# A change to a kernel

A Trainium2 kernel in raw Bass. Each change is traced through the code before it is run; then its result is given, and at the end why.

## The inputs

From the reference program:

~~~python
D_MODEL = 1024
BATCH = 1
SEQ = 256
DEPTH = 1
RMS_EPS = 1e-6
NEG_INF = -1e30
POOL_WIDTH = D_MODEL // 2
POOL_WINDOWS = (2, 4, 8, 16)
POOL_GROUPS = len(POOL_WINDOWS)
POOL_GW = POOL_WIDTH // POOL_GROUPS
RWKV_HEAD_DIM = 64
RWKV_WIDTH = D_MODEL // 2
RWKV_HEADS = RWKV_WIDTH // RWKV_HEAD_DIM
DECAY_LORA = 32
AAA_LORA = 32
GATE_LORA = 96
RWKV_GN_EPS = 64e-5
NSA_HEAD_DIM = 64
NSA_WIDTH = D_MODEL
NSA_HEADS = NSA_WIDTH // NSA_HEAD_DIM
NSA_KV_HEADS = 4
NSA_GROUP = NSA_HEADS // NSA_KV_HEADS
NSA_KV_WIDTH = NSA_KV_HEADS * NSA_HEAD_DIM
N_NSA_BRANCHES = 3
CMP_BLOCK = 32
CMP_STRIDE = 16
CMP_HIDDEN = 256
SLC_BLOCK = 64
N_SELECT = 8
WINDOW = 512
NSA_Q_BLOCK = 64
FORCE_BONUS = 1e3
N_BUCKETS = 32
MAX_EXACT = 16
MAX_DISTANCE = 128
N_BRANCHES = 3
POOL_COLS = POOL_WIDTH
RWKV_COLS = 3 * RWKV_WIDTH + DECAY_LORA + AAA_LORA + GATE_LORA
NSA_COLS = NSA_WIDTH + 2 * N_NSA_BRANCHES * NSA_KV_WIDTH + N_NSA_BRANCHES * NSA_HEADS
N_GROUPS = 4
EXPERTS_PER_GROUP = 8
~~~

The reference program's inputs, by name, type and shape:

~~~text
x: float32 [1, 256, 1024]
rel_bias: float32 [32, 16]
norm_mix: float32 [1, 1024]
w_in: float32 [1, 1024, 4816]
pool_w: float32 [1, 4, 128, 128]
pool_scale: float32 [1, 512]
rw_mu: float32 [1, 1696]
rw_w0: float32 [1, 512]
rw_w_up: float32 [1, 32, 512]
rw_a0: float32 [1, 512]
rw_a_up: float32 [1, 32, 512]
rw_g_up: float32 [1, 96, 512]
rw_k_k: float32 [1, 512]
rw_k_a: float32 [1, 512]
rw_r_k: float32 [1, 8, 64]
rw_gn_w: float32 [1, 512]
rw_gn_b: float32 [1, 512]
cmp_pos_k: float32 [1, 32, 64]
cmp_w1_k: float32 [1, 2048, 256]
cmp_w2_k: float32 [1, 256, 64]
cmp_pos_v: float32 [1, 32, 64]
cmp_w1_v: float32 [1, 2048, 256]
cmp_w2_v: float32 [1, 256, 64]
w_branch: float32 [1, 2048, 1024]
w_merge: float32 [1, 1024, 3072]
b_merge: float32 [1, 3072]
w_out: float32 [1, 1024, 1024]
norm_ffn: float32 [1, 1024]
w_router_grp: float32 [1, 1024, 4]
b_router_grp: float32 [1, 4]
w_router_exp: float32 [1, 1024, 32]
b_router_exp: float32 [1, 32]
w_exp_gate: float32 [1, 32, 1024, 256]
w_exp_up: float32 [1, 32, 1024, 256]
w_exp_down: float32 [1, 32, 256, 1024]
norm_final: float32 [1024]
~~~

## The kernel

This version passes the check below. Parts that the changes do not touch are left out, as marked.

~~~python
import math
from contextlib import ExitStack
import numpy as np
import concourse.bass as bass
from concourse import mybir
F32 = mybir.dt.float32
ALU = mybir.AluOpType
ACT = mybir.ActivationFunctionType
AXX = mybir.AxisListType.X
P = 128
D = 1024
S = 256
NT = S // P
# ... lines 14 to 17 left out
NH, NG = 16, 4
DH = 64
NCMP, CSTRIDE, CBLOCK = 15, 16, 32
# ... lines 21 to 44 left out
GANG = 4
NGANG = E // GANG
CAP = 32
GCH = 12
# ... lines 49 to 55 stand in the diff
BY_MERGE = (19, 20)
EARLY = BY_NSA + BY_RWKV + BY_BRANCH + BY_MERGE
ORDER = EARLY + tuple(range(FRING)) + (21,)
NSLOT = len(ORDER)
NWORK = 34 * S + 392
LOW = 8 * S + 296
def slot_of(c):
    return ORDER[c % NSLOT]
def uses_of(c):
    return c // NSLOT + 1 + (NFRONT // FRING if slot_of(c) < FRING else 0)
# ... lines 66 to 81 left out
def columns(parts):
    at, out = 0, {}
# ... lines 84 to 86 left out
    return out, at
PARAMS, NPARAMS = columns([
    ("lora_up", RW), ("g_up", RW), ("pool_w", PW), ("w2_k", 2 * DH), ("w2_v", 2 * DH),
    ("pos_k", 16), ("pos_v", 16), ("rel", NH),
    ("g_mix", 8), ("g_ffn", 8), ("mu", 14), ("w0", 4), ("a0", 4), ("k_k", 4), ("k_a", 4), ("r_k", 4),
    ("gn_w", 4), ("gn_b", 4), ("pool_scale", 4), ("b_merge", 24), ("b_router", NGRP + E)])
# ... lines 93 to 99 stand in the diff
NDEAD = 2 * SLOT
def t5_bucket(dist):
    n = np.maximum(dist, 0)
    nf = np.maximum(n, 1).astype(np.float32)
    large = 16 + (np.log(nf / np.float32(16)) / np.float32(math.log(8)) * np.float32(16)).astype(np.int32)
    return np.where(n < 16, n, np.minimum(large, NB - 1))
def constants():
    c = np.zeros((P, NCONSTS), np.float32)
    def put(name, a):
        lo, hi = CONSTS[name]
        c[:a.shape[0], lo:hi] = a.reshape(a.shape[0], hi - lo)
# ... lines 111 to 114 left out
    before, upto = sc < tc, sc <= tc
# ... lines 116 to 119 left out
    put("level", np.concatenate(level, 1) * 1.0)
    dist = np.arange(384) - P
    put("onehot", np.concatenate([(np.arange(NB)[:, None] == t5_bucket(dist)[None, :]) * -1.0,
# ... lines 123 to 128 stand in the diff
    put("neghalf", np.full((P, 8), -0.5))
    put("falling", np.broadcast_to(E - np.arange(E), (P, E)) * 1.0)
    return c
def build_layer(nc, x, params, consts, front, experts, g_final, out, bias_rows):
    ctx = ExitStack()
    with ctx:
# ... lines 135 to 138 left out
        def like(ap, shape):
            return ap.to_broadcast(shape)
# ... lines 141 to 144 left out
        dead = table[:, LATE_CONSTS:LATE_CONSTS + NDEAD]
# ... lines 146 to 167 left out
        def cn(name, rows=P):
            lo, hi = CONSTS[name]
            return con[0:rows, lo:hi]
        ident = cn("ident")
# ... lines 172 to 198 left out
        probT = tokf[:, 1024:2048].rearrange("p (b n) -> p b n", b=2)
        xf = xcmp[:, :, :, :].rearrange("p b j n -> p (b j n)")
# ... lines 201 to 211 stand in the diff
        merged = arbk[:, 8:16, :]
        macc = t2[:, 0:2, :]
# ... lines 214 to 250 left out
        res, gspread, squared = [store(slot_of(NCHUNK - NSLOT + n)).rearrange("p (i d) -> p i d", i=2) for n in range(3)]
# ... lines 252 to 254 left out
        bank = [ctx.enter_context(nc.psum_tensor(f"bank{b}", [P, 512], F32)) for b in range(8)]
        total = [[bank[2], bank[6]], [bank[3], bank[7]]]
        loaded = [sem(f"slot_loaded{s}") for s in range(NSLOT)]
        taken = sem("chunks_taken")
        bank_full = [sem(f"bank_full{b}") for b in range(8)]
        bank_free = [sem(f"bank_free{b}") for b in range(8)]
        names = [
# ... lines 262 to 265 left out
            "k_ready", "v_ready", "u_ready", "gx_ready", "gelu_tanh", "decay_tanh", "rate_tanh", "kk_root",
            "hidT_ready", "cmp_kv_ready", "decay_exp", "cexp_ready", "cprobT_ready", "exp_ready", "probT_ready",
            "tok_ready", "w_ready", "rhs_ready", "xu_ready", "gn_ready", "gsig_ready", "router_exp",
            "gtanh_ready", "wselT_ready", "ghidT_ready",
# ... lines 270 to 276 stand in the diff
            "moe_ready", "member_ready", "crowd_ready", "sel_ready", "wsel_ready", "dense_chain", "gath_ready",
            "ghid_ready", "final_ready", "hT2_ready", "gains_ready", "gains_spread", "gfin_ready", "late_loaded1", "late_loaded2", "late_loaded3", "squared", "last_total", "last_in", "last_root", "front_gained", "front_scaled", "dve_chain"]
        q = {n: sem(n) for n in names}
        def ordinal():
            seen = {}
            def nth(b):
                seen[b] = seen.get(b, -1) + 1
                return seen[b]
            return nth
        plan = {}
        nth = ordinal()
        def hand(name, b):
            assert name not in plan
            plan[name] = (b, nth(b))
# ... lines 291 to 377 left out
        steps = iter(RWKV_STEPS[BEFORE:DURING])
# ... lines 379 to 387 stand in the diff
                hand_after(step)
# ... lines 389 to 406 left out
        def full(eng, name):
            b, n = plan[name]
            eng.wait_ge(bank_full[b], n + 1)
            return bank[b]
        def chainer(eng, own):
            count = {}
            def chain(ins, name=None, hold=True):
                name = name or own
                count[name] = count.get(name, 0) + 1
                ins.then_inc(q[name], 1)
                if hold:
                    eng.wait_ge(q[name], count[name])
# ... lines 419 to 422 left out
        def _(sp):
# ... lines 424 to 431 left out
            for s in range(1, FRING):
                if s == FRING // 2:
                    sp.dma_start(con[:, LEAD_CONSTS:], consts[:, LEAD_CONSTS:]).then_inc(q["small_loaded"], 16)
                    sp.dma_start(par[:, 0:LEAD_PARAMS], params[:, 0:LEAD_PARAMS]).then_inc(q["small_loaded"], 16)
                sp.dma_start(ring[:, s * SLOT:(s + 1) * SLOT], front[s]).then_inc(loaded[s], 16)
            sp.wait_ge(q["win_row"], 1)
            sp.dma_start(bias_rows, arbk[0:NH, 0:2, :].rearrange("p a b -> p (a b)")[:, 0:384])\
                .then_inc(q["win_stored"], 16)
            sp.wait_ge(q["win_stored"], 16)
            sp.dma_start(bias, bass.AP(bias_rows.tensor, 1, [[1, P], [384, NH], [1, 256]]))\
                .then_inc(q["win_ready"], 16)
            sp.dma_start(gchan, bass.AP(g_final.tensor, 0, [[KD, P], [1, KD]])).then_inc(q["gfin_loaded"], 16)
            with sp.Fori(1, NFRONT // FRING) as rnd:
                for s in range(FRING):
                    sp.wait_ge(taken, rnd * FRING + (s + 1 - FRING))
                    sp.dma_start(ring[:, s * SLOT:(s + 1) * SLOT], front[rnd * FRING + s]).then_inc(loaded[s], 16)
            for c in range(len(EARLY), NCHUNK - GANG):
                if c < NSLOT:
                    sp.wait_ge(taken, min(NFRONT, NFRONT - FRING + 1 + c - len(EARLY)))
                else:
                    sp.wait_ge(taken, NFRONT + 1 + c - NSLOT)
                sp.dma_start(store(slot_of(c)), experts[c // GCH, c % GCH]).then_inc(loaded[slot_of(c)], 16)
            for p, (f0, f1, lo, w) in enumerate(PIECES):
                for c in range(NCHUNK - GANG, NCHUNK):
                    if p == 0:
# ... lines 457 to 463 stand in the diff
            sp.wait_ge(q["stored"], 16 * NT)
        @block.tensor
        def _(pe):
            def begin(name):
                b, n = plan[name]
                if n:
                    pe.wait_ge(bank_free[b], n)
                return bank[b]
            def end(ins, name):
                ins.then_inc(bank_full[plan[name][0]], 1)
            def chunk(n):
                pe.wait_ge(loaded[n % FRING], 16 * (n // FRING + 1))
# ... lines 476 to 484 left out
            def mm(o, l, r, k, n):
                return first(pe.matmul(o, l, r, start=(k == 0), stop=(k == n - 1)))
# ... lines 487 to 507 left out
            def part(o, n, i, k, lo, cols, col):
# ... lines 509 to 578 left out
            pe.wait_ge(q["xcmp_ready"], 2)
            pe.wait_ge(q["zeroed"], 2)
            mlp = begin("mlp")
            for half in range(2):
                if half:
                    pe.wait_ge(q["pool_ready"], 1)
# ... lines 585 to 592 left out
                for j in range(8):
                    for b in range(2):
                        last = mm(mlp[64 * b:64 * b + 64, 0:256], xcmp[:, b, half * 8 + j, :], w[b][:, j, :], half * 8 + j, 16)
                for _ in range(1 + 2 * half):
                    pe_take()
            end(last, "mlp")
            project("q2", C_Q[2])
            project("q3", C_Q[3])
            pe.wait_ge(q["gelu_ready"], 1)
            o = begin("hidT")
            for f in range(2):
                last = first(pe.transpose(o[:, f * P:(f + 1) * P], gx[:, f * P:(f + 1) * P], ident))
            end(last, "hidT")
            project("ks", C_KS)
            pe.wait_ge(q["hidT_ready"], 1)
            w2k = pr("w2_k").rearrange("p (f v) -> p f v", f=2)
            w2v = pr("w2_v").rearrange("p (f v) -> p f v", f=2)
            o = begin("kcb")
            for p in range(2):
# ... lines 612 to 621 stand in the diff
                o = begin(f"bonus{n}")
                end(pe.matmul(o[:, :], cn("headsum"), mix[:, 4 + 2 * n:6 + 2 * n, :], start=True, stop=True), f"bonus{n}")
            def values(name, c, i):
                w = chunk(c).rearrange("p (k c) -> p k c", k=KD)
                o = bank[plan[name][0]] if i else begin(name)
# ... lines 627 to 631 left out
            def early(step):
# ... lines 633 to 635 left out
                ts = slice(i * P, (i + 1) * P)
# ... lines 637 to 693 left out
            def late(step):
# ... lines 695 to 697 left out
                ts = slice(i * P, (i + 1) * P)
# ... lines 699 to 757 left out
            def after(step):
# ... lines 759 to 763 left out
                elif kind == "local":
                    ybank = [begin(f"y{i}{p}") for p in range(2)]
                    for h in range(RH):
# ... lines 767 to 771 left out
                        for c in range(2):
                            rows = slice(64 * c, 64 * c + 64)
                            last = pe.matmul(ybank[p][rows, m * DH:(m + 1) * DH], amat[rows, h, 3, :],
                                             vrow[rows, h * DH:(h + 1) * DH], start=False, stop=False,
                                             skip_group_check=True)
                    last.then_inc(q["y_local"], 1)
            def turned(name, parts):
                o = begin(name)
                for b, part in enumerate(parts):
                    last = pe.transpose(o[:, b * P:(b + 1) * P], part, ident)
                end(last, name)
            def products(i, pair):
                obank = [begin(f"A{i}{pair}{p}") for p in range(2)]
                for mm_ in range(2):
                    m = 2 * pair + mm_
                    for j, left in enumerate((bf, kf)):
                        for c in range(2):
                            ts = slice(i * P + 64 * c, i * P + 64 * c + 64)
# ... lines 790 to 811 left out
            def weigh(g, u, o):
                pe.wait_ge(q["probT_ready"], g * 6 + u + 1)
                i = 0 if u < 2 else 1
                for b in range(2):
                    br, kb = (b, 0) if u < 2 else ((u - 2) // 2, b)
                    for p in range(2):
                        last = pe.matmul(o[64 * p:64 * p + 64, :].rearrange("p (h t) -> p h t", h=2)[:, :, i * P:(i + 1) * P],
# ... lines 819 to 833 stand in the diff
                for m in range(8):
                    g = m // 2
                    last = pe.matmul(o[:, 2 * m * nc_:2 * (m + 1) * nc_], qT[:, m, i * P:(i + 1) * P],
                                     kcb[:, :, g * NCMP:g * NCMP + nc_], start=True, stop=True)
                end(last, f"cs{i}")
# ... lines 839 to 853 left out
            def gate_matmuls(share):
                for x in share:
# ... lines 856 to 859 left out
                    if m == 1 and k == KD - 1:
                        end(last, f"mg{j}")
# ... lines 862 to 864 left out
            slot = iter(range(DURING - BEFORE))
# ... lines 866 to 885 stand in the diff
                share = gate_share(next(slot))
# ... lines 887 to 901 left out
            pe.wait_ge(q["nsa_ready"], NG)
# ... lines 903 to 980 left out
            pe.sem_inc(taken, owed[0] + 1)
# ... lines 982 to 984 left out
            def hold_residual(i, n):
                pe.wait_ge(bank_free[(2, 3)[i] + 4 * n], before_loop[(2, 3)[i] + 4 * n])
                pe.matmul(total[i][n][:, :], ident, tok[:, i, n * 512:(n + 1) * 512], start=True, stop=False,
                          skip_group_check=True).then_inc(q["residual_held"], 1)
            hold_residual(0, 0)
            for b in (0, 1):
                pe.wait_ge(bank_free[b], before_loop[b])
# ... lines 992 to 995 left out
            pe.matmul(o[:, E:3 * E], cn("ones"), like(member[:, 0:1, :], [P, 2, E]), start=False, stop=False,
                      skip_group_check=True)
            end(pe.matmul(o[:, 2 * E:3 * E], cn("ones"), member[:, 1, :], start=False, stop=True,
                          skip_group_check=True), "places")
            hold_residual(0, 1)
            pe.wait_ge(q["crowd_ready"], 1)
            most = pe.value_load(crowd[0:1, 0:1], min_val=0, max_val=S)
# ... lines 1003 to 1008 stand in the diff
                    pe.matmul(bank[n][:, :], cn("ones"), gdiag[:, n * 512:(n + 1) * 512], start=True, stop=True)\
                        .then_inc(q["gains_spread"], 1)
            def gathered_experts():
                def gate_up(gang, k):
                    w = weights(gang * GCH + k).rearrange("p (e n) -> p e n", e=GANG)
# ... lines 1014 to 1028 left out
                for j in (4, 5):
                    pe.wait_ge(bank_free[j], before_loop[j])
# ... lines 1031 to 1039 left out
                for gang in range(NGANG):
# ... lines 1041 to 1067 left out
                    def down_part(o, lo, w, fs=(0, 1), release=False):
                        for f in fs:
                            for e in range(GANG):
                                last = pe.matmul(o[CAP * e:CAP * (e + 1), 0:w], ghidT[:, f, CAP * e:CAP * (e + 1)],
                                                 down[e][:, f, lo:lo + w], start=(f == 0), stop=(f == 1))
                                if release and f and e < GANG - 1:
                                    last.then_inc(taken, 1)
                        if f:
                            last.then_inc(q["downed"], 1)
# ... lines 1077 to 1088 left out
                    else:
                        pe.wait_ge(q["gfin_ready"], 2)
                        def scatter_last(n, i):
                            pe.wait_ge(q["ydown_ready"], gang * 2 + n + 1)
# ... lines 1093 to 1110 stand in the diff
                for n in range(2):
                    hold_residual(1, n)
                pe.wait_ge(q["xn2_ready"], NT)
# ... lines 1114 to 1121 stand in the diff
                        for half in range(2):
                            pe.wait_ge(bank_free[4 + half], before_loop[4 + half] + 2 * r)
                            for kk in range(4):
                                k = 4 * half + kk
                                last = pe.transpose(bank[4 + half][:, kk * P:(kk + 1) * P], tok[:, i, k * P:(k + 1) * P], ident)
                            last.then_inc(bank_full[4 + half], 1)
                        pe.wait_ge(q["hT2_ready"], 2 * r + 2)
                        for e in range(GANG):
                            b = e % 2
                            pe.wait_ge(bank_free[b], before_loop[b] + 2 * r + e // 2)
# ... lines 1132 to 1135 left out
                        for half in range(2):
                            pe.wait_ge(q["ghid_ready"], 4 * r + 2 * half + 2)
                            pe.wait_ge(bank_free[4 + half], before_loop[4 + half] + 2 * r + 1)
# ... lines 1139 to 1152 left out
                    pe.sem_inc(taken, GCH)
                pe.sem_inc(q["scattered"], NT * len(LAST))
# ... lines 1155 to 1160 left out
        def _(pool):
            pool.memset(rawf[:, :], 0.0).then_inc(q["zeroed"], 1)
            pool.memset(xcmp[:, :, :, NG * NCMP:64], 0.0).then_inc(q["zeroed"], 1)
            pool.memset(state[:, 0, :, :], 0.0).then_inc(q["zeroed"], 1)
            pool.wait_ge(q["lead_loaded"], 32)
            def inverse_root(n, lo, hi):
                pool.wait_ge(q["rms_in"], n + 1)
                pool.tensor_tensor(stat[:, 8 + lo:8 + hi], stat[:, lo:hi], cn("neghalf")[:, lo:hi], ALU.pow)\
# ... lines 1169 to 1174 stand in the diff
                pool.wait_ge(q["amat_ready"], 4 * (i + 1))
                for n in range(1, 6):
# ... lines 1177 to 1185 left out
        def _(act):
            def copy(o, i_, scale=1.0):
                return act.activation(o, i_, ACT.Copy, scale=scale)
            def flat(o):
                return o[:, :].rearrange("p (a t) -> p a t", a=2)
            count = {}
            def give(ins, name, job):
                count[name] = count.get(name, 0) + 1
                ins.then_inc(q[name], 1)
                act.wait_ge(q[name], count[name])
                act.sem_inc(bank_free[plan[job][0]], 1)
# ... lines 1197 to 1202 left out
            for i, n in enumerate((0, 3)):
                act.wait_ge(q[f"x_loaded{i}"], 16)
                act.activation(t13[:, 4 * i:4 * i + 2, :].rearrange("p c t -> p (c t)"), tok[:, i, 512:D], ACT.Square,
                               scale=1.0 / 32.0, accum_out=stat[:, 20 + i:21 + i]).then_inc(q["x_squared"], 1)
# ... lines 1207 to 1236 left out
            for n in range(2):
                b0 = full(act, f"aup{n}")
                for m in range(2):
                    c = 2 * n + m
                    ins = act.activation(kf[:, c, :], b0[:, m * S:(m + 1) * S], ACT.Tanh, bias=halves[:, 4 + c:5 + c],
                                         scale=0.5)
# ... lines 1243 to 1250 left out
            act.wait_ge(q["kk_max"], 2)
            act.activation(t3[:, :, :], t3[:, :, :], ACT.Sqrt).then_inc(q["kk_root"], 1)
            act.wait_ge(q["log_ready"], 1)
            act.activation(t3[:, :, :], t2[:, :, :], ACT.Exp).then_inc(q["decay_exp"], 1)
            act.wait_ge(q["log_ready"], 2)
            act.activation(t1[:, :, :], t1[:, :, :], ACT.Exp).then_inc(q["decay_exp"], 1)
            act.activation(t2[:, :, :], t2[:, :, :], ACT.Exp, scale=-1.0).then_inc(q["decay_exp"], 1)
# ... lines 1258 to 1260 left out
            def keys(b, name):
# ... lines 1262 to 1266 left out
                give(ins, "k_ready", name)
            def values(b, name):
                b0 = full(act, name)
                give(copy(vtok[:, b, :, :], flat(b0)), "v_ready", name)
            queries(0)
            queries(1)
            b0 = full(act, "mlp")
            give(copy(gx, b0[:, 0:256]), "gx_ready", "mlp")
            act.wait_ge(q["gelu_in"], 1)
            act.activation(gy, gy, ACT.Tanh, scale=GELU_C).then_inc(q["gelu_tanh"], 1)
# ... lines 1277 to 1290 stand in the diff
                    return
                kind, i, which = step
# ... lines 1293 to 1326 left out
            def exps(g, u):
# ... lines 1328 to 1330 left out
                for b in range(nb):
                    pb = prob[:, n % 2, b * w:(b + 1) * w]
# ... lines 1333 to 1343 stand in the diff
                    for m in range(2):
                        c = 8 + 8 * (j % 3) + 2 * (j // 3) + m
                        ins = act.activation(gsig[j][:, m, :], b0[:, m * S:(m + 1) * S], ACT.Tanh,
                                             bias=halves[:, c:c + 1], scale=0.5)
                    give(ins, "gsig_ready", f"mg{j}")
            for s in range(BEFORE):
                early(RWKV_STEPS[s])
                late(RWKV_STEPS[s])
# ... lines 1352 to 1358 stand in the diff
            exps(0, 0)
            values(1, "vw")
            steps = iter(RWKV_STEPS[BEFORE:DURING])
            slot = iter(range(DURING - BEFORE))
            for n, (g, u) in enumerate(UNITS):
# ... lines 1364 to 1372 stand in the diff
                early(step)
                if n + 1 < len(UNITS):
                    exps(*UNITS[n + 1])
                b0 = full(act, f"pT{g}{u}")
                give(copy(probT[:, n % 2, :], b0[:, :]), "probT_ready", f"pT{g}{u}")
                late(step)
            gate_tanh(gates_done(DURING - BEFORE - 1))
            act.wait_ge(q["nsa_ready"], NG)
            act.dma_start(tok[:, :, :], x.rearrange("(i p) d -> p i d", p=P)).then_inc(q["x_again"], 16)
            def early_loads(slots):
                for s in slots:
                    c = ORDER.index(s)
                    act.dma_start(store(s), experts[c // GCH, c % GCH]).then_inc(loaded[s], 16)
# ... lines 1386 to 1401 left out
            act.activation(rt("ge"), rt("ge"), ACT.Exp).then_inc(q["router_exp"], 1)
            def second_weight():
                act.wait_ge(q["router_in"], 2)
                act.activation(rt("w2"), rt("w2"), ACT.Exp).then_inc(q["router_exp"], 1)
            act.wait_ge(q["crowd_ready"], 1)
            most = act.value_load(crowd[0:1, 0:1], min_val=0, max_val=S)
            def spread_gains():
# ... lines 1409 to 1414 stand in the diff
                act.wait_ge(q["last_total"], 1)
                act.activation(stat[:, i:i + 1], stat[:, 26 + 4 * i:27 + 4 * i], ACT.Sqrt, bias=stat[:, 18 + i:19 + i])\
                    .then_inc(q["last_root"], 1)
            def finish():
                act.wait_ge(q["front_gained"], NT)
                for i in range(NT):
                    act.wait_ge(q["last_in"], i + 1)
                    copy(res[:, i, 0:512], res[:, i, 0:512], scale=stat[:, 8 + i:9 + i]).then_inc(q["front_scaled"], 1)
                act.wait_ge(q["front_scaled"], NT)
                act.wait_ge(q["final_ready"], NT)
                act.dma_start(out[(NT - 1) * P:NT * P, :], res[:, NT - 1, :]).then_inc(q["stored"], 16)
            SQUARES = [(n, i) for n in range(len(LAST)) for i in range(NT)]
            def sum_squares(n, i):
                lo, w = LAST[n]
                act.wait_ge(q["scattered"], NT * n + i + 1)
                act.activation(squared[:, i, lo:lo + w], total[i][lo // 512][:, lo % 512:lo % 512 + w],
                               ACT.Square, scale=1.0 / 32.0, accum_out=stat[:, 24 + 4 * i + n:25 + 4 * i + n]).then_inc(q["squared"], 1)
            def gathered_experts():
# ... lines 1433 to 1438 left out
                for gang in range(NGANG):
                    if gang:
                        act.wait_ge(q["wsel_turned"], gang + 1)
                        copy(wselT, bank[5][:, 2 * P:4 * P].rearrange("p (i t) -> p i t", i=2)).then_inc(q["wselT_ready"], 1)
                    act.wait_ge(q["gate_up"], gang + 1)
                    act.activation(gtanh, bank[4][:, 0:DE], ACT.Tanh, scale=0.5).then_inc(q["gtanh_ready"], 1)
                    if gang == 0:
                        act.wait_ge(q["wsel_turned"], 1)
                        copy(wselT, bank[5][:, 2 * P:4 * P].rearrange("p (i t) -> p i t", i=2)).then_inc(q["wselT_ready"], 1)
# ... lines 1448 to 1450 left out
                    copy(ghidT, bank[5][:, 0:2 * P].rearrange("p (f s) -> p f s", f=2)).then_inc(q["ghidT_ready"], 1)
                    def downed(n, o, lo, w):
                        act.wait_ge(q["downed"], gang * 2 + n + 1)
                        copy(ydown[:, lo:lo + w], o[:, 0:w]).then_inc(q["ydown_ready"], 1)
                    if gang < NGANG - 1:
# ... lines 1456 to 1461 stand in the diff
                            if n == len(LAST) - 1:
                                root(i)
                        finish()
            def dense_experts():
# ... lines 1466 to 1468 left out
                for i in range(NT):
                    copy(tok[:, i, :], tok[:, i, :], scale=stat[:, 8 + i:9 + i]).then_inc(q["xn2_ready"], 1)
                act.wait_ge(q["wsel_ready"], 1)
                for gang in range(NGANG):
                    for i in range(NT):
                        r = gang * NT + i
                        for e in range(GANG):
                            b = e % 2
                            act.wait_ge(bank_full[b], before_loop[b] + 2 * r + e // 2 + 1)
                            act.activation(hid[:, e, :], bank[b][:, 0:DE], ACT.Tanh, scale=0.5).then_inc(q["gtanh_ready"], 1)
                        for half in range(2):
                            act.wait_ge(bank_full[4 + half], before_loop[4 + half] + 2 * r + 2)
                            copy(hidm[:, 2 * half:2 * half + 2, :, :],
# ... lines 1482 to 1487 stand in the diff
                        root(i)
# ... lines 1489 to 1494 left out
        def _(dve):
# ... lines 1496 to 1498 left out
            def tt(o, a, b, op):
                return dve.tensor_tensor(o, a, b, op)
            def ts(o, a, s1, s2, op0, op1=None):
                return dve.tensor_scalar(o, a, s1, s2, op0, op1) if op1 is not None else \
                    dve.tensor_scalar(o, a, s1, None, op0)
# ... lines 1504 to 1509 left out
            def normalise(i):
                dve.wait_ge(q["root_ready"], i + 1)
                for n in range(2):
                    part = slice(512 * n, 512 * (n + 1))
# ... lines 1514 to 1585 left out
            for m in range(4):
                for c in range(NCH):
                    cs = slice(c * CH, (c + 1) * CH)
                    chain(dve.tensor_tensor_scan(t2[:, m, cs], cn("ones")[:, 0:CH], t1[:, m, cs], 0.0, ALU.mult, ALU.add),
                          hold=(m == 3 and c == 3))
# ... lines 1591 to 1605 left out
            dve.sem_inc(q["log_ready"], 1)
            ins = tt(t1[:, :, :], t2[:, :, :], t1[:, :, :], ALU.subtract)
            chain(ins)
            dve.sem_inc(q["log_ready"], 1)
# ... lines 1610 to 1629 left out
            dve.wait_ge(q["gx_ready"], 1)
            for p in range(2):
                chain(dve.memset(kcb[64 * (1 - p):64 * (1 - p) + 64, p, :], 0.0), "keys_zeroed", hold=False)
            chain(tt(gy, gx, gx, ALU.mult))
            chain(ts(gy, gy, 0.044715, 1.0, ALU.mult, ALU.add))
            chain(tt(gy, gy, gx, ALU.mult), "gelu_in")
            dve.wait_ge(q["gelu_tanh"], 1)
            chain(stt(gy, gy, 1.0, gx, ALU.add, ALU.mult))
            chain(ts(gx, gy, 0.5, None, ALU.mult), "gelu_ready")
            for n in range(2):
                b0 = full(dve, f"poolmix{n}")
# ... lines 1641 to 1646 stand in the diff
                dve.sem_inc(bank_free[plan[f"bonus{n}"][0]], 1)
            def attended(g):
                b0 = full(dve, f"o{g}")
                chain(dve.tensor_copy(yT[:, 8 + 2 * g:10 + 2 * g, :], flat(b0)), "nsa_ready")
                dve.sem_inc(bank_free[plan[f"o{g}"][0]], 1)
# ... lines 1652 to 1658 stand in the diff
                dve.sem_inc(bank_free[plan[f"cs{i}"][0]], 1)
                mx = astat[:, 32:48]
                chain(dve.tensor_reduce(mx, cp, AXX, ALU.min))
                chain(ts(mx, mx, 1.0e20, None, ALU.min))
# ... lines 1663 to 1669 stand in the diff
                chain(ts(sm, sm, 1e-30, None, ALU.max))
                chain(dve.reciprocal(sm, sm))
                chain(tt(sm, sm, gate_t[:, i, 0::3], ALU.mult))
                chain(tt(cp, cp, like(sm[:, :, None], [P, NH, nc_]), ALU.mult), "cprob_ready")
            def logits(g, u):
# ... lines 1675 to 1688 left out
                dve.sem_inc(bank_free[plan[f"s{g}{u}"][0]], 1)
# ... lines 1690 to 1706 left out
            def rwkv(step):
# ... lines 1708 to 1729 left out
                elif kind == "local":
# ... lines 1731 to 1735 left out
                    for c in range(2):
                        b0 = full(dve, f"fc{i}{c}")
                        bv = b0[:, :].rearrange("p (m j v) -> p m j v", m=4, j=2)
                        chain(tt(fc[:, c, :, 0, :], bv[:, :, 0, :], like(cn("eye64")[:, None, :], [P, 4, DH]), ALU.add),
                              hold=False)
# ... lines 1741 to 2031 left out
def kernel(**inputs):
# ... lines 2033 to 2038 left out
    def put(name, v):
        lo, hi = PARAMS[name]
        par[:v.shape[0], lo:hi] = v
# ... lines 2042 to 2068 left out
    for c0, at, n in ((C_K, r0 + RW, 2), (C_R, r0, 2), (C_V, r0 + 2 * RW, 2), (C_KC, n0 + 1024, 1), (C_VC, n0 + 1280, 1),
                      (C_Q[0], n0, 2), (C_Q[2], n0 + 512, 2), (C_KS, n0 + 1536, 1), (C_KW, n0 + 2048, 1), (C_VS, n0 + 1792, 1),
                      (C_VW, n0 + 2304, 1), (C_POOL, 0, 2)):
# ... lines 2072 to 2097 left out
    rows = nc.dram_tensor("bias_rows", (NH, 384), F32, kind="Internal").ap()
# ... lines 2099 to 2101 left out
~~~

## The check

Each version is built for the chip and then run in the instruction-level simulator with its race detector on. The run must end, and the outputs must be finite and agree with the reference within bounds. A version can fail by a data race, a semaphore race, a deadlock, NaN or inf, wrong values, a read of memory that it has not written, or a refusal by the build. The simulator fills memory that was never written with NaN and refuses most reads of bytes that still belong to an earlier tile.

## Change 1, to the kernel above

~~~diff
--- before.py
+++ after.py
@@ -49,7 +49,7 @@
 NCHUNK = NGANG * GCH
 HALVES = ((0, 512), (512, 512))
 LAST = ((0, 512), (512, 256), (768, 256))
-PIECES = ((0, 2, 0, 512), (0, 1, 512, 512), (1, 2, 512, 256), (1, 2, 768, 256))
+PIECES = ((0, 1, 0, 512), (1, 2, 0, 512), (0, 2, 512, 256), (0, 1, 768, 256), (1, 2, 768, 256))
 BY_NSA = (5, 8, 9, 10, 12)
 BY_RWKV = (6, 13, 14, 15, 16, 22)
 BY_BRANCH = (4, 7, 11, 17, 18)
@@ -93,7 +93,7 @@
 CONSTS, NCONSTS = columns([
     ("ident", P), ("neghalf", 8), ("ones", P), ("earlier", P), ("falling", E),
     ("headsum", P), ("intra", 4 * CH), ("level", 6 * CH),
-    ("onehot", 384), ("eye64", DH), ("count", 4 * 16)])
+    ("onehot", 384), ("eye64", DH), ("count", 4 * 16), ("heads", 8)])
 LEAD_PARAMS = PARAMS["g_mix"][0]
 LEAD_CONSTS = CONSTS["ones"][0]
 LATE_CONSTS = CONSTS["headsum"][0]
@@ -123,6 +123,7 @@
                                   np.where(dist < 0, -NEG, 0.0)[None]]))
     put("eye64", np.eye(P)[:, :DH] + np.eye(P)[:, DH:])
     w = np.array([2, 4, 8, 16])
+    put("heads", r[:, None] // 16 == np.arange(8)[None, :])
     put("count", np.broadcast_to(1.0 / np.minimum(np.arange(16)[None] + 1, w[:, None]), (P, 4, 16)))
     put("ones", np.ones((P, P)))
     put("earlier", (r[:, None] < r[None, :]) * 1.0)
@@ -201,11 +202,13 @@
         gx = xf[:, 0:256]
         gy = xf[:, 256:512]
         hidT = xf[:, 1024:1280].rearrange("p (f n) -> p f n", f=2)
-        kcb = xf[:, 1700:1820].rearrange("p (q n) -> p q n", q=2)
-        vcb = xf[0:NCMP, 1324:1580].rearrange("p (g v) -> p g v", g=NG)
-        cprob = [xf[:, lo:lo + NH * n].rearrange("p (h n) -> p h n", h=NH)
-                 for lo, n in ((1580, 7), (1024, NCMP))]
-        cprobT = xf[0:NCMP, 0:1024].rearrange("p (i h t) -> p i h t", i=2, h=4)
+        at = NCONSTS - LATE_CONSTS + 8 * DH
+        kcb = dead[:, at:at + 2 * NG * NCMP].rearrange("p (q n) -> p q n", q=2)
+        hidV = xf[:, 512:1024].rearrange("p (f n) -> p f n", f=2)
+        vblock = xf[:, 0:1024].rearrange("p (b h v) -> p b h v", b=2, h=8)
+        cprobT = xf[:, 1024:1536].rearrange("p (b i t) -> p b i t", b=2, i=NT)
+        cpads = xf[:, 1536:2048]
+        cprob = [cpads[:, 256 * i:256 * (i + 1)].rearrange("p (h n) -> p h n", h=NH) for i in range(NT)]
         astat = small[:, 64:128]
         gsig = [spare[:, lo:lo + 512].rearrange("p (m t) -> p m t", m=2)
                 for lo in list(range(14336, 16384, 512)) + list(range(6144, 8192, 512)) + list(range(0, 2048, 512))]
@@ -270,7 +273,7 @@
             "ydown_ready",
             "gathered", "wsel_turned", "gate_up", "hid_turned", "downed", "scattered", "residual_held",
             "halves_ready", "rms_in", "xn_ready", "hT_ready", "hT_odd_ready", "y_local", "xn2_ready", "raw_used", "mix_ready", "win_row",
-            "xcmp_ready", "pool_ready", "kk_sq_ready", "kk_max", "gelu_in", "gelu_ready", "log_ready",
+            "vblock_ready", "xcmp_ready", "pool_ready", "kk_sq_ready", "kk_max", "gelu_in", "gelu_ready", "log_ready",
             "lora_g_ready", "pool_out", "bonus_ready", "rwkv_ready", "cexp_in", "cprob_ready", "exp_in",
             "prob_ready", "nsa_ready", "amat_ready", "z_ready", "x_ready", "rx_ready", "fc_ready",
             "state_ready", "ynorm_ready", "yrw_ready", "gated", "merged_ready", "sum_ready", "router_in",
@@ -379,9 +382,9 @@
         for n, (g, u) in enumerate(UNITS):
             if u == 0:
                 step = next(steps)
-                hand(f"cT{g}0", 2)
+                if g == 0:
+                    hand("cT", 2)
                 hand_early(step)
-                hand(f"cT{g}1", 2)
                 hand_late(step)
                 hand(f"o{g}", 7 if g == NG - 1 else 3)
                 hand_gates(next(slot))
@@ -457,7 +460,7 @@
                         sp.wait_ge(taken, NFRONT + 1 + c - NSLOT)
                     part = store(slot_of(c)).rearrange("p (f d) -> p f d", f=2)[:, f0:f1, lo:lo + w]
                     whole = experts[c // GCH, c % GCH].rearrange("p (f d) -> p f d", f=2)[:, f0:f1, lo:lo + w]
-                    sp.dma_start(part, whole).then_inc(q[f"late_loaded{p}"] if p else loaded[slot_of(c)], 16)
+                    sp.dma_start(part, whole).then_inc(q[f"late_loaded{p - 1}"] if p > 1 else loaded[slot_of(c)], 16)
             sp.wait_ge(q["final_ready"], 1)
             sp.wait_ge(q["front_scaled"], 1)
             sp.dma_start(out[0:P, :], res[:, 0, :]).then_inc(q["stored"], 16)
@@ -612,10 +615,12 @@
                 for f in range(2):
                     last = mm(o[64 * p:64 * p + 64, 0:60], w2k[:, f, :], hidT[:, f, 0:60], f, 2)
             end(last, "kcb")
+            pe.wait_ge(q["hidT_ready"], 2)
             o = begin("vcb")
             for g in range(NG):
                 for f in range(2):
-                    last = mm(o[0:NCMP, g * 64:g * 64 + 64], hidT[:, f, 64 + g * NCMP:64 + (g + 1) * NCMP], w2v[:, f, :], f, 2)
+                    last = mm(o[64 * (g % 2):64 * (g % 2) + 64, (g // 2) * DH:(g // 2 + 1) * DH],
+                              hidV[:, f, g * 64:(g + 1) * 64], w2v[:, f, :], f, 2)
             end(last, "vcb")
             pe.wait_ge(q["bonus_ready"], 1)
             for n in range(2):
@@ -819,15 +824,10 @@
                                          vtok[:, br, kb, g * DH:(g + 1) * DH], probT[:, p, b * 2 * P:(b + 1) * 2 * P],
                                          start=False, stop=(b == 1 and (u < 2 or u >= 4)), skip_group_check=True)
                 return last
-            def turn_compressed(g, i):
-                nc_ = 7 if i == 0 else NCMP
-                o = begin(f"cT{g}{i}")
-                for b in range(4):
-                    p, hp = b // 2, b % 2
-                    last = pe.transpose(o[0:nc_, b * P:(b + 1) * P], cprob[i][:, 4 * g + 2 * hp + p, :], ident)
-                end(last, f"cT{g}{i}")
+            def turn_compressed():
+                turned("cT", [cpads[:, 256 * i + P * b:256 * i + P * (b + 1)] for b in range(2) for i in range(NT)])
             pe.wait_ge(q["q_ready"], 4)
-            pe.wait_ge(q["cmp_kv_ready"], 2)
+            pe.wait_ge(q["cmp_kv_ready"], 1)
             for i in range(NT):
                 nc_ = 7 if i == 0 else NCMP
                 o = begin(f"cs{i}")
@@ -866,20 +866,19 @@
             for n, (g, u) in enumerate(UNITS):
                 if u == 0:
                     step = next(steps)
-                    turn_compressed(g, 0)
+                    if g == 0:
+                        turn_compressed()
                     early(step)
-                    turn_compressed(g, 1)
                     share = gate_share(next(slot))
                     gate_matmuls(share[:len(share) // 2])
                     late(step)
                     acc = begin(f"o{g}")
-                    for i in range(NT):
-                        nc_ = 7 if i == 0 else NCMP
-                        pe.wait_ge(q["cprobT_ready"], 2 * g + i + 1)
-                        for p in range(2):
-                            last = pe.matmul(acc[64 * p:64 * p + 64, :].rearrange("p (h t) -> p h t", h=2)[:, :, i * P:(i + 1) * P],
-                                             vcb[0:nc_, g, :], cprobT[0:nc_, i, 2 * p:2 * p + 2, :], start=(i == 0),
-                                             stop=False, skip_group_check=True)
+                    pe.wait_ge(q["vblock_ready"], 1)
+                    pe.wait_ge(q["cprobT_ready"], 1)
+                    for hp in range(2):
+                        h = 4 * (g % 2) + 2 * hp
+                        pe.matmul(acc[:, hp * S:(hp + 1) * S], vblock[:, g // 2, h:h + 2, :], cprobT[:, g // 2, :, :],
+                                  start=(hp == 0), stop=False, skip_group_check=True)
                     gate_matmuls(share[len(share) // 2:])
                     after(step)
                 step = next(steps)
@@ -1003,6 +1002,9 @@
             def weights(c):
                 pe.wait_ge(loaded[slot_of(c)], 16 * uses_of(c))
                 return store(slot_of(c))
+            def second_half():
+                for c in range(NCHUNK - GANG, NCHUNK):
+                    pe.wait_ge(loaded[slot_of(c)], 16 * (uses_of(c) + 1))
             def spread_gains():
                 pe.wait_ge(q["gains_ready"], 1)
                 for n in range(2):
@@ -1093,18 +1095,19 @@
                             if n == 2:
                                 pe.wait_ge(q["squared"], NT + i + 1)
                             scatter(i, *LAST[n]).then_inc(q["scattered"], 1)
-                        down_part(bank[0], *LAST[0])
+                        down_part(bank[0], *LAST[0], fs=(0,))
+                        second_half()
+                        down_part(bank[0], *LAST[0], fs=(1,))
                         scatter_last(0, 0)
                         pe.wait_ge(q["late_loaded1"], 16 * GANG)
-                        down_part(bank[1], *LAST[1], fs=(0,))
-                        down_part(bank[4], *LAST[2], fs=(0,))
+                        down_part(bank[1], *LAST[1])
                         scatter_last(0, 1)
                         pe.wait_ge(q["late_loaded2"], 16 * GANG)
-                        down_part(bank[1], *LAST[1], fs=(1,))
+                        down_part(bank[4], *LAST[2], fs=(0,))
                         scatter_last(1, 0)
+                        scatter_last(1, 1)
                         pe.wait_ge(q["late_loaded3"], 16 * GANG)
                         down_part(bank[4], *LAST[2], fs=(1,))
-                        scatter_last(1, 1)
                         scatter_last(2, 0)
                         scatter_last(2, 1)
             def dense_experts():
@@ -1114,8 +1117,9 @@
                 for gang in range(NGANG):
                     held = [weights(gang * GCH + c) for c in range(GCH)]
                     if gang == NGANG - 1:
-                        for p in range(1, len(PIECES)):
-                            pe.wait_ge(q[f"late_loaded{p}"], 16 * GANG)
+                        second_half()
+                        for p in range(2, len(PIECES)):
+                            pe.wait_ge(q[f"late_loaded{p - 1}"], 16 * GANG)
                     slot = [held[c].rearrange("p (e n) -> p e n", e=GANG) for c in range(8)]
                     for i in range(NT):
                         r = gang * NT + i
@@ -1169,6 +1173,8 @@
                     .then_inc(q["root_ready"], 1)
             for i in range(NT):
                 inverse_root(i, i, i + 1)
+            pool.wait_ge(q["gx_ready"], 1)
+            pool.memset(cpads, 0.0).then_inc(q["zeroed"], 1)
             pool.wait_ge(q["small_loaded"], 32)
             level = cn("level").rearrange("p (n t) -> p n t", n=6)
             for i in range(NT):
@@ -1277,14 +1283,18 @@
             queries(2)
             queries(3)
             b0 = full(act, "hidT")
-            give(copy(hidT, b0[:, 0:256].rearrange("p (f n) -> p f n", f=2)), "hidT_ready", "hidT")
+            copy(hidT, b0[:, 0:256].rearrange("p (f n) -> p f n", f=2)).then_inc(q["hidT_ready"], 1)
+            for f in range(2):
+                own = b0[:, f * P + 64:f * P + 124].rearrange("p (g n) -> p g n", g=NG)
+                own = bass.AP(own.tensor, own.offset, [list(own.ap[0]), [NCMP, NG], [0, 4], [1, 16]])
+                ins = copy(hidV[:, f, :].rearrange("p (g r n) -> p g r n", g=NG, r=4), own)
+            count["hidT_ready"] = 1
+            give(ins, "hidT_ready", "hidT")
             b0 = full(act, "kcb")
             act.wait_ge(q["keys_zeroed"], 2)
             for p in range(2):
                 ins = copy(kcb[64 * p:64 * p + 64, p, :], b0[64 * p:64 * p + 64, 0:60])
             give(ins, "cmp_kv_ready", "kcb")
-            b0 = full(act, "vcb")
-            give(copy(vcb, b0[0:NCMP, 0:256].rearrange("p (g v) -> p g v", g=NG)), "cmp_kv_ready", "vcb")
             keys(0, "ks")
             def early(step):
                 if step is None:
@@ -1333,11 +1343,9 @@
                     ins = act.activation(pb, pb, ACT.Exp, scale=-1.0, bias=astat[:, 8 * (n % 2) + b:8 * (n % 2) + b + 1],
                                          accum_out=astat[:, 16 + 8 * (n % 2) + b:17 + 8 * (n % 2) + b])
                 ins.then_inc(q["exp_ready"], 1)
-            def turned_compressed(g, i):
-                nc_ = 7 if i == 0 else NCMP
-                b0 = full(act, f"cT{g}{i}")
-                give(copy(cprobT[0:nc_, i, :, :], b0[0:nc_, :].rearrange("p (h t) -> p h t", h=4)), "cprobT_ready",
-                     f"cT{g}{i}")
+            def turned_compressed():
+                b0 = full(act, "cT")
+                give(copy(cprobT, b0[:, :].rearrange("p (b i t) -> p b i t", b=2, i=NT)), "cprobT_ready", "cT")
             def gate_tanh(gates):
                 for j in gates:
                     b0 = full(act, f"mg{j}")
@@ -1352,7 +1360,8 @@
                 if s == 0:
                     for i in range(NT):
                         act.wait_ge(q["cexp_in"], i + 1)
-                        act.activation(cprob[i], cprob[i], ACT.Exp, scale=-1.0).then_inc(q["cexp_ready"], 1)
+                        cp = cprob[i][:, :, 0:7 if i == 0 else NCMP]
+                        act.activation(cp, cp, ACT.Exp, scale=-1.0).then_inc(q["cexp_ready"], 1)
                     keys(1, "kw")
                 elif s == 1:
                     values(0, "vs")
@@ -1364,9 +1373,9 @@
                 if u == 0:
                     step = next(steps)
                     gate_tanh(gates_done(next(slot) - 1))
-                    turned_compressed(g, 0)
+                    if g == 0:
+                        turned_compressed()
                     early(step)
-                    turned_compressed(g, 1)
                     late(step)
                 step = next(steps)
                 gate_tanh(gates_done(next(slot) - 1))
@@ -1409,6 +1418,7 @@
                 for n in range(2):
                     act.wait_ge(q["gains_spread"], n + 1)
                     copy(gfin[:, n * 512:(n + 1) * 512], bank[n][:, :]).then_inc(q["gfin_ready"], 1)
+            def any_root():
                 act.activation(stat[:, 20:21], cn("ones")[:, 0:1], ACT.Sqrt)
             def root(i):
                 act.wait_ge(q["squared"], 2 * NT + i + 1)
@@ -1456,6 +1466,7 @@
                         for n, (lo, w) in enumerate(HALVES):
                             downed(n, bank[n], lo, w)
                     else:
+                        any_root()
                         downed(0, bank[0], *LAST[0])
                         for n, i in SQUARES:
                             sum_squares(n, i)
@@ -1482,6 +1493,7 @@
                                  bank[4 + half][:, :].rearrange("p (e f t) -> p e f t", e=2, f=2))\
                                 .then_inc(q["ghidT_ready"], 1)
                 spread_gains()
+                any_root()
                 for n, i in SQUARES:
                     sum_squares(n, i)
                     if n == len(LAST) - 1:
@@ -1641,6 +1653,12 @@
                 chain(tt(yT[:, 2 * n:2 * n + 2, :], flat(b0),
                          like(pr("pool_scale")[:, 2 * n:2 * n + 2, None], [P, 2, S]), ALU.mult), "pool_out")
                 dve.sem_inc(bank_free[plan[f"poolmix{n}"][0]], 1)
+            b0 = full(dve, "vcb")
+            blocks = [P, 2, 8, DH]
+            chain(tt(vblock, like(b0[:, 0:2 * DH].rearrange("p (b v) -> p b v", b=2)[:, :, None, :], blocks),
+                     like(cn("heads")[:, None, :, None], blocks), ALU.mult), "vblock_ready", hold=False)
+            dve.wait_ge(q["vblock_ready"], 1)
+            dve.sem_inc(bank_free[plan["vcb"][0]], 1)
             for n in range(2):
                 b0 = full(dve, f"bonus{n}")
                 chain(tt(mix[:, 4 + 2 * n:6 + 2 * n, :], flat(b0), mix[:, 8 + 2 * n:10 + 2 * n, :], ALU.mult))
@@ -1652,7 +1670,9 @@
             for i in range(NT):
                 nc_ = 7 if i == 0 else NCMP
                 b0 = full(dve, f"cs{i}")
-                cp = cprob[i]
+                if i == 0:
+                    dve.wait_ge(q["zeroed"], 4)
+                cp = cprob[i][:, :, 0:nc_]
                 first = CBLOCK - 1 + (P if i == 0 else 0)
                 back = bass.AP(biasf.tensor, biasf.offset + S - 1 - first, [list(biasf.ap[0]), [S, NH], [-CSTRIDE, nc_]])
                 chain(tt(cp, b0[:, 0:NH * nc_].rearrange("p (h n) -> p h n", h=NH), back, ALU.add))
@@ -1663,7 +1683,7 @@
                 chain(tt(cp, cp, like(mx[:, :, None], [P, NH, nc_]), ALU.subtract), "cexp_in")
             for i in range(NT):
                 nc_ = 7 if i == 0 else NCMP
-                cp = cprob[i]
+                cp = cprob[i][:, :, 0:nc_]
                 dve.wait_ge(q["cexp_ready"], i + 1)
                 sm = astat[:, 32:48]
                 chain(dve.tensor_reduce(sm, cp, AXX, ALU.add))
~~~

### Trace

1. The hunks, in order.
- `PIECES`: five pieces; pieces 0 and 1 are the f=0 and f=1 halves of columns 0:512.
- `CONSTS` gains `heads` (8 columns), so `NCONSTS` grows by 8; `put("heads", ...)` fills it.
- Views: `kcb` moves to `dead`; new `hidV` xf 512:1024, `vblock` xf 0:1024, `cprobT` xf 1024:1536, `cpads` xf 1536:2048, `cprob[i]` as 16x16 inside `cpads`.
- New semaphore `vblock_ready`.
- Plan: one `cT` on bank 2 replaces eight.
- SP: pieces 0 and 1 increment `loaded[slot]`; pieces 2..4 increment `late_loaded1..3`.
- PE: `vcb` from `hidV` after `hidT_ready` 2; `turn_compressed` is four transposes; `cmp_kv_ready` wait drops to 1; new `acc` matmuls; `second_half`; last gang reordered; dense waits.
- Pool: memset of `cpads`, `zeroed` +1.
- ACT: `hidV` copies, `vcb` copy removed, `turned_compressed`, Exp on `cp`, `any_root` split off.
- DVE: `vblock` product, `zeroed` 4 wait, `cp` slices.

2. Late loads. For each c in the last four chunks SP issues piece 0 with `.then_inc(loaded[slot_of(c)], 16)`, after `sp.wait_ge(taken, ...)` under `if p == 0`. For p=1 the condition `p > 1` is false, so piece 1 also increments `loaded[slot_of(c)]` by 16, and no SP wait stands between p=0 and p=1. With U = `uses_of(c)`, the slot's semaphore stands at 16(U-1) before these DMAs and ends at 16(U+1).

3. Which waits read it? `weights(c)` has `pe.wait_ge(loaded[slot_of(c)], 16 * uses_of(c))`, and `second_half` waits for `16 * (uses_of(c) + 1)`. The second value is the total and needs both DMAs. The first is 16U, halfway. Is it met only by piece 0? The Trainium skill, DMA: Bandwidth & Descriptors, states that each engine posts its own +1, that completion is not FIFO per issuing engine, and that with two DMAs in flight on one semaphore the later one's early completions can fill the count before the earlier has landed. SP issues p0 for four chunks, then p1 for the same four at once; nothing ties p1's issue to p0's completion or to PE's wait. So 16U can be met by piece 1, or by a mix.

4. Is that wait executed? In the dense path `held = [weights(gang * GCH + c) for c in range(GCH)]` at gang = NGANG-1 covers c up to NCHUNK-1, so it waits at 16U on all four slots; `second_half()` follows before any read, so the data is safe there but the halfway wait remains. In the gathered path the line defining `down` is left out. The printed change runs `down_part(bank[0], *LAST[0], fs=(0,))` before `second_half()`, reading `down[e][:, 0, 0:512]`, which is piece 0; the only printed wait on `loaded` for expert chunks below the total is `weights`. That read rests on the ambiguous value. Before the change each slot had one DMA per 16. This is a semaphore fault independent of timing, in the last gang.

5. Remaining late waits. `late_loaded1` at 64 is the total for piece 2 (both f, 512:768) and precedes `down_part(bank[1], *LAST[1])`. `late_loaded2` covers (f0, 768:1024) before `fs=(0,)` on bank 4; `late_loaded3` covers f1. `downed` still rises three times: bank 0 at f=1, bank 1, bank 4 at f=1. `scatter_last(1, 0)` waits `ydown_ready` gang*2+2, which follows the second `downed`, already issued. No cycle shows.

6. Pool memset of `cpads`, xf 1536:2048. `xcmp` is [2,16,64] = 2048 columns; PE's `mlp` reads it, ACT's `full(act, "mlp")` then gives `gx_ready`, and Pool waits `gx_ready` 1. The earlier Pool memset of `xcmp` padding precedes PE's `zeroed` 2 wait only if two of three increments include it; that is unchanged. `zeroed` totals 4, and `dve.wait_ge(q["zeroed"], 4)` is the total, ahead of the first `cp` write. Pool's added wait on `gx_ready` needs nothing later from Pool in the printed lines.

7. `hidV` copies. The pattern reads `b0` at f*128+64+15g+n, n<16, with a zero step repeated 4 times. The largest column is 128+64+45+15 = 252 < 256, inside what the two transposes wrote. Four dimensions with partitions from dim 0 only. Column 124 (g=3, n=15) comes from `mlp` row 124, produced from zero padding, finite. xf 512:1024 was last read by `mlp`, ordered through `gx_ready` on ACT itself. `hidT_ready` goes 1 (hidT copy), then 2 on the f=1 copy, same engine; `give` waits 2 before freeing the bank. PE waits 1 for `kcb`, 2 for `vcb`.

8. `vcb`: g=0 partitions 0:64 cols 0:64; g=1 64:128 cols 0:64; g=2 0:64 cols 64:128; g=3 64:128 cols 64:128. Each group closes before the next `start`, which clears bits and leaves data. Partition 64(g%2)+16r+n holds block n of group g.

9. `vblock` writes xf 0:1024, over `gx`, `gy`, `hidV`. `full(dve, "vcb")` follows the last PE read of `hidV` and the `gx` transposes; `gy` was last touched in DVE's chain. One PSUM input, one SBUF input, fp32. `heads` masks partition//16 == h. Head 8b+h belongs to group 2b+h//4, and partition 16h+n = 64(h//4)+16(h%4)+n matches step 8.

10. `cT`: part (b,i) is `cpads` 256i+128b.., heads 8b..8b+7 by 16 columns, landing at column (2b+i)*128, matching `"p (b i t)"`. Pad columns stay zero, so n=15 (and n≥7 for i=0) contribute nothing. The wait on `cprob_ready` before `turn_compressed` is left out. `cprobT` overwrites `hidT`, last read by `kcb` earlier on PE than `cT`.

11. `acc`: g=1, hp=0 gives h=4, heads 4,5 in partitions 0:64 and 64:128, columns 0:256; hp=1 gives heads 6,7, columns 256:512. This equals the old head 4g+2hp+p. `start` at hp=0 clears the bank on all quadrants, hp=1 overwrites, `weigh` accumulates. `cprobT` and `vblock` now live through all four g; whether later code reuses xf is left out.

12. `kcb` at `dead[at:at+120]`, `at` past the late constants plus 512; which view holds those neighbouring columns is left out. DVE zeroes the off-halves, ACT waits `keys_zeroed` 2, PE waits `cmp_kv_ready` 1, now the total. `any_root` writes stat 20 with no increment, next to `sum_squares` on columns 24 and above; the instruction existed before inside `spread_gains`.

13. Weighing. The compressed-attention rewrite closes in every printed place; its open points (`dead` overlap, xf reuse) lie in unseen lines. The certain fault is steps 2 to 4: two unordered DMAs on each `loaded[slot]` with a wait at the halfway value 16U. A detector could report the piece-0 read as a data race instead, but the wait comes first. The forecast is a semaphore race.

Verdict before the run: it fails with a semaphore race (chance of passing: 12 in 100).

### Result

The version failed with a semaphore race.

~~~text
SemaphoreRace: PE (I-3629) waits for semaphore $105 slot_loaded5 >= 80, which can be met by SP (I-262) (incremented it to 80) and also by SP (I-269) (incremented it to 96): on hardware the wait may pass after either.
~~~

## Trying a fix

Steps 2 to 4 found this: PE's wait at 80 on `slot_loaded5` is `16 * uses_of(c)`, and SP's I-262 and I-269 are pieces 0 and 1. Piece 1 needs separate counting; `win_stored`, already waited for by SP at 16, can supply it without another semaphore.

~~~diff
--- before.py
+++ after.py
@@ -461,5 +461,6 @@
                     part = store(slot_of(c)).rearrange("p (f d) -> p f d", f=2)[:, f0:f1, lo:lo + w]
                     whole = experts[c // GCH, c % GCH].rearrange("p (f d) -> p f d", f=2)[:, f0:f1, lo:lo + w]
-                    sp.dma_start(part, whole).then_inc(q[f"late_loaded{p - 1}"] if p > 1 else loaded[slot_of(c)], 16)
+                    landed = q[f"late_loaded{p - 1}"] if p > 1 else q["win_stored"] if p else loaded[slot_of(c)]
+                    sp.dma_start(part, whole).then_inc(landed, 16)
             sp.wait_ge(q["final_ready"], 1)
             sp.wait_ge(q["front_scaled"], 1)
@@ -1004,6 +1005,5 @@
                 return store(slot_of(c))
             def second_half():
-                for c in range(NCHUNK - GANG, NCHUNK):
-                    pe.wait_ge(loaded[slot_of(c)], 16 * (uses_of(c) + 1))
+                pe.wait_ge(q["win_stored"], 16 * (GANG + 1))
             def spread_gains():
                 pe.wait_ge(q["gains_ready"], 1)
~~~

The wait at 80 now counts piece 0 alone. `win_stored` holds 16 before SP issues four piece-1 loads, then ends at 80, exactly what `second_half` needs in both expert paths. Earlier waits at 16 stay safe because SP orders the new increments after the counted one. A left-out increment of `win_stored` could upset the total; unseen reuse around `dead` or `xf` could expose a second fault. Passing is likely. Chance of passing: 85 in 100.

The patched version passed the check.

The run confirms that giving piece 1 its own count removes the race, in the simulator and not on a chip. The patch cures the fault and keeps the split: piece 0 is still read before `second_half()`, with no new wait on SP. It gives up a `win_stored` that serves one purpose. Its total of 80 counts only printed increments, so it rested on left-out lines holding no other. No other printed place needs mending.

## Why change 1 failed

The deciding rule is that, for DMAs that share a semaphore, an increment which a wait did not count is safe only when it is ordered after the wait or after the increments that the wait counted; piece 1's was ordered after neither. The rule on in-flight DMAs that share a semaphore comes from the Trainium skill, DMA: Bandwidth & Descriptors.

Before the change, `if p else` left one DMA per use on each `loaded[slot]`, and SP's wait on `taken` kept a slot's next use behind PE's release of it.

A chip could be harmed: `down_part(bank[0], *LAST[0], fs=(0,))` reads piece 0 before `second_half()` and could see stale weights (not run). The dense path waits for both pieces before reading.

The trace in hindsight. Steps 2 and 3 decided the case and hold: two DMAs in flight on one semaphore, and a wait at 16U below its total of 16(U+1). One sentence of step 2, that no SP wait stands between p=0 and p=1, is true only between the two rounds: for the first three of the four slots, the `taken` waits of the chunks after it stand between its piece 0 and its piece 1. Those waits follow PE's release of earlier chunks and not the landing of piece 0, so they order nothing here. Step 4 rested partly on the left-out line defining `down`; the message confirms a PE wait at the halfway value but does not say which path ran. Step 6 took the total of 4 for `zeroed` from the printed increments. The doubts of steps 10 to 12 (the `cprob_ready` wait, reuse of xf, the neighbours of `kcb` in `dead`) rested on left-out lines; the patched version keeps those views and passes in the simulator, so the check found no fault there.

To carry over. When a load is split into more DMA pieces, list for each semaphore the DMAs that can be in flight together and check that every wait that counts one of them counts them all. For a piece that is read before the others have landed, either issue the others only after it has landed, or count the pieces apart: with a new semaphore, or with one whose earlier increments have all been waited for before the DMA that now uses it is issued.
